# A change to a kernel

A Trainium2 kernel in raw Bass for eight cores. Each change is traced through the code before it is run; then its result is given, and at the end why.

## The inputs

From the reference program:

~~~python
D_MODEL = 1024
BATCH = 8
SEQ = 2048
DEPTH = 2
CHUNK = 64
N_MIXERS = 2
N_ATTN_LAYERS = (DEPTH + 1) // 2
N_LRU_LAYERS = DEPTH // 2
N_HEADS = 16
HEAD_DIM = D_MODEL // N_HEADS
LEFT_CHUNKS = 8
BAND_CHUNKS = LEFT_CHUNKS + 1
MAX_REL_DIST = 128
LRU_WIDTH = D_MODEL
LRU_BLOCKS = 16
LRU_BLOCK_W = LRU_WIDTH // LRU_BLOCKS
LRU_C = 8.0
CONV_WIDTH = 4
D_FF = 2816
NORM_EPS = 1e-6
MASK_VALUE = -1e30
kernel_name = "hybrid_chunked_attn_rglru_macaron"
def setup_inputs(seed: int = 0) -> dict:
    key = jax.random.key(seed)
    ks = jax.random.split(key, 24)
    na, nl = N_ATTN_LAYERS, N_LRU_LAYERS
    u = jax.random.uniform(ks[20], (nl, LRU_WIDTH), jnp.float32, minval=0.9, maxval=0.999)
    s_lam = u ** (1.0 / LRU_C)
    lam = jnp.log(s_lam) - jnp.log1p(-s_lam)
    return {
        "x": _normal(ks[0], (BATCH, SEQ, D_MODEL), 1.0),
        "norm_ffn_pre": 1.0 + _normal(ks[1], (DEPTH, D_MODEL), 0.1),
        "ffn_pre_w_in": _normal(ks[2], (DEPTH, D_MODEL, 2 * D_FF), D_MODEL ** -0.5),
        "ffn_pre_w_out": _normal(ks[3], (DEPTH, D_FF, D_MODEL), D_FF ** -0.5),
        "norm_mix": 1.0 + _normal(ks[4], (DEPTH, D_MODEL), 0.1),
        "norm_ffn_post": 1.0 + _normal(ks[5], (DEPTH, D_MODEL), 0.1),
        "ffn_post_w_in": _normal(ks[6], (DEPTH, D_MODEL, 2 * D_FF), D_MODEL ** -0.5),
        "ffn_post_w_out": _normal(ks[7], (DEPTH, D_FF, D_MODEL), D_FF ** -0.5),
        "attn_w_in": _normal(ks[8], (na, D_MODEL, 3 * D_MODEL), D_MODEL ** -0.5),
        "attn_q_gain": 1.0 + _normal(ks[9], (na, HEAD_DIM), 0.1),
        "attn_k_gain": 1.0 + _normal(ks[10], (na, HEAD_DIM), 0.1),
        "attn_rel_bias": _normal(ks[11], (na, N_HEADS, 2 * MAX_REL_DIST + 1), 0.5),
        "attn_w_out": _normal(ks[12], (na, D_MODEL, D_MODEL), D_MODEL ** -0.5),
        "lru_w_in": _normal(ks[13], (nl, D_MODEL, 2 * LRU_WIDTH), D_MODEL ** -0.5),
        "lru_conv_w": _normal(ks[14], (nl, CONV_WIDTH, LRU_WIDTH), CONV_WIDTH ** -0.5),
        "lru_conv_b": _normal(ks[15], (nl, LRU_WIDTH), 0.02),
        "lru_w_a": _normal(ks[16], (nl, LRU_BLOCKS, LRU_BLOCK_W, LRU_BLOCK_W), LRU_BLOCK_W ** -0.5),
        "lru_b_a": _normal(ks[17], (nl, LRU_WIDTH), 0.1),
        "lru_w_x": _normal(ks[18], (nl, LRU_BLOCKS, LRU_BLOCK_W, LRU_BLOCK_W), LRU_BLOCK_W ** -0.5),
        "lru_b_x": _normal(ks[19], (nl, LRU_WIDTH), 0.1),
        "lru_lambda": lam,
        "lru_w_out": _normal(ks[21], (nl, LRU_WIDTH, D_MODEL), LRU_WIDTH ** -0.5),
    }
~~~

## The kernel

This version passes the check below. Parts that the changes do not touch are left out, as marked.

~~~python
import contextlib
import numpy as np
import concourse.bass as bass
import concourse.mybir as mybir
from concourse.bass_utils import run_bass_kernel_spmd
F32 = mybir.dt.float32
BF16 = mybir.dt.bfloat16
AF = mybir.ActivationFunctionType
ALU = mybir.AluOpType
D = 1024
SEQ = 2048
NB = 8
NCH = 8
NT = 4
TT = 512
DFF = 2816
NF = 22
EPS = 1e-6
NHEAD = 16
GROUPS = [5, 5, 4, 4, 4]
GMAX = 5
ENGS = ("pe", "act", "dve", "pool", "sp")
class T:
    __slots__ = ("name", "last_w", "readers")
    def __init__(self, name=""):
        self.name = name
        self.last_w = None
        self.readers = []
class Op:
    __slots__ = ("eng", "fn", "idx", "deps", "needs_inc", "inc_val", "is_dma", "dma_sem_id", "dma_val")
    def __init__(self, eng, fn, is_dma=False):
        self.eng = eng
        self.fn = fn
        self.idx = -1
        self.deps = []
        self.needs_inc = False
        self.inc_val = 0
        self.is_dma = is_dma
        self.dma_sem_id = None
        self.dma_val = 0
class Prog:
    def __init__(self):
        self.ops = {e: [] for e in ENGS}
        self.pending = {e: [] for e in ENGS}
        self.dma_counts = []
    def new_dma_sem(self):
        self.dma_counts.append(0)
        return len(self.dma_counts) - 1
# ... lines 49 to 58 left out
        self.pending[op.eng] = []
# ... lines 60 to 73 left out
    def op(self, eng, fn, reads=(), writes=(), extra=()):
        self.pending[eng].extend(extra)
        return self._add(Op(eng, fn), list(reads), list(writes))
    def dma(self, eng, fn, sem_id, reads=(), writes=(), extra=()):
        op = Op(eng, fn, is_dma=True)
        op.dma_sem_id = sem_id
        self.dma_counts[sem_id] += 16
        op.dma_val = self.dma_counts[sem_id]
        self.pending[eng].extend(extra)
        return self._add(op, list(reads), list(writes))
    def barrier(self, engs=("pe", "act", "dve")):
        lasts = [self.ops[e][-1] for e in engs if self.ops[e]]
        for e in engs:
            self.pending[e].extend(lasts)
    def emit(self, nc, final_wait_ops=()):
# ... lines 89 to 100 left out
        with contextlib.ExitStack() as st:
            esem = {e: st.enter_context(nc.semaphore("s_" + e)) for e in ENGS}
            dsem = [st.enter_context(nc.semaphore("d_%d" % i)) for i in range(nd)]
            block = st.enter_context(nc.Block())
            def run(e, eng):
                waited_e = {x: 0 for x in ENGS}
                waited_d = [0] * nd
                for op in self.ops[e]:
                    waits = []
                    for d in op.deps:
# ... lines 111 to 114 left out
                        else:
                            if d.eng == e and e == "pe":
                                continue
                            if waited_e[d.eng] < d.inc_val:
                                waits.append((esem[d.eng], d.inc_val))
                                waited_e[d.eng] = d.inc_val
                    best = {}
                    for sem, val in waits:
                        k = id(sem)
                        if k not in best or best[k][1] < val:
                            best[k] = (sem, val)
                    waits = list(best.values())
                    embed = None
                    if waits and not op.is_dma:
                        embed = waits.pop()
                    for sem, val in waits:
                        eng.wait_ge(sem, val)
                    ins = op.fn(eng)
                    if embed is not None:
# ... lines 134 to 144 left out
            def _(eng):
                run("sp", eng)
            @block.tensor
            def _(eng):
                run("pe", eng)
            @block.scalar
            def _(eng):
                run("act", eng)
            @block.vector
            def _(eng):
                run("dve", eng)
            @block.gpsimd
            def _(eng):
                run("pool", eng)
CV_GAIN = 0
CV_QG = 48
CV_KG = 49
CV_CW = 50
CV_CB = 82
CV_BA = 90
CV_BX = 98
CV_LAM = 106
CV_C = 114
NCV = 130
DC_NEGC = 64
NDC = 80
class Builder:
    def __init__(self, n_sub=6):
        self.n_sub = n_sub
        self.nc = bass.Bass("TRN2", target_bir_lowering=False)
        self.P = Prog()
# ... lines 176 to 186 left out
        self.lwout_d = dt("lru_wout", [D, D], F32, kind="ExternalInput").ap()
# ... lines 188 to 190 left out
        self.arena_t = nc.alloc_sbuf_tensor("arena", [128, nbytes // 2], BF16)
        self.arena_bytes = nbytes
        self.off = 0
        self.pall = nc.alloc_psum_tensor("ps", [128, 8 * 512], F32)
        self.psum = [self.pall[:, i * 512:(i + 1) * 512] for i in range(8)]
        self.ps_t = [T("ps%d" % i) for i in range(8)]
        self.xT = self.alloc([128, NCH, SEQ], F32)
        self.x_t = [[T() for _ in range(NT)] for _ in range(NCH)]
        self.hT = self.alloc([128, NCH, SEQ], BF16)
        self.h_t = [[T() for _ in range(NT)] for _ in range(NCH)]
# ... lines 201 to 203 left out
        self.dc_t = T("dc")
# ... lines 205 to 207 left out
        self.rs2 = self.alloc([128, 2 * TT], F32)
        self.rs = [self.rs2[:, 0:TT], self.rs2[:, TT:2 * TT]]
        self.rs_t = [T(), T()]
# ... lines 211 to 215 left out
        self.WAflat = self.alloc([128, 3 * 3072], BF16)
        self.WA = [self.WAflat[:, i * 3072:(i + 1) * 3072] for i in range(3)]
        self.WA_t = [T() for _ in range(3)]
        self.WA_sem = [self.P.new_dma_sem() for _ in range(3)]
        self.NWB = 2 * GMAX
        self.WBflat = self.alloc([128, self.NWB * 1024], BF16)
        self.WBall = self.WBflat.rearrange("p (a b) -> p a b", a=self.NWB)
        self.WB_t = [T() for _ in range(self.NWB)]
        self.WB_sem = [self.P.new_dma_sem() for _ in range(self.NWB)]
        self.bias_sem = self.P.new_dma_sem()
        self.norm_done = set()
        self.arena_base = self.off
        self.sem_c = self.P.new_dma_sem()
        self.sem_x = [self.P.new_dma_sem() for _ in range(NCH)]
        self.sem_o = self.P.new_dma_sem()
        self.sem_misc = self.P.new_dma_sem()
        self.wa_cnt = 0
        self.out_ops = []
    def alloc(self, shape, dtype):
        esz = 4 if dtype == F32 else 2
        n = 1
        for s in shape[1:]:
            n *= s
        nb = n * esz
        off = self.off
        self.off = (off + nb + 63) // 64 * 64
        assert self.off <= self.arena_bytes, ("SBUF overflow", self.off, self.arena_bytes)
        v = self.arena_t[:, off // 2: off // 2 + nb // 2]
        if dtype == F32:
            v = v.bitcast(F32)
        if len(shape) == 3:
            v = v.rearrange("p (a b) -> p a b", a=shape[1])
        elif len(shape) == 4:
            v = v.rearrange("p (a b c) -> p a b c", a=shape[1], b=shape[2])
        return v
    def phase_begin(self):
        self.off = self.arena_base
        if getattr(self, "pre_norm_lasts", None):
            self.phase_lasts = self.pre_norm_lasts
            self.pre_norm_lasts = None
        else:
            self.phase_lasts = [self.P.ops[e][-1] for e in ("pe", "act", "dve") if self.P.ops[e]]
        for e in ("pe", "act", "dve"):
            self.P.pending[e].extend(self.phase_lasts)
    def mm(self, bank, out_ap, lhsT, rhs, start, stop, reads):
        self.P.op("pe", lambda e: e.matmul(out_ap, lhsT, rhs, start=start, stop=stop),
                  reads=reads, writes=[self.ps_t[bank]])
    def act(self, out, in_, func, reads, writes, scale=None, bias=None):
        kw = {}
        if scale is not None:
            kw["scale"] = scale
        if bias is not None:
            kw["bias"] = bias
        self.P.op("act", lambda e: e.activation(out=out, in_=in_, func=func, **kw), reads=reads, writes=writes)
    def stt(self, out, in0, scalar, in1, op0, op1, reads, writes):
        self.P.op("dve", lambda e: e.scalar_tensor_tensor(out=out, in0=in0, scalar=scalar, in1=in1, op0=op0, op1=op1),
                  reads=reads, writes=writes)
    def tt(self, out, in0, in1, op, reads, writes, eng="dve"):
        self.P.op(eng, lambda e: e.tensor_tensor(out=out, in0=in0, in1=in1, op=op), reads=reads, writes=writes)
    def ts(self, out, in0, s1, s2, op0, op1, reads, writes, eng="dve"):
        if op1 is None:
            self.P.op(eng, lambda e: e.tensor_scalar(out=out, in0=in0, scalar1=s1, scalar2=None, op0=op0),
                      reads=reads, writes=writes)
        else:
            self.P.op(eng, lambda e: e.tensor_scalar(out=out, in0=in0, scalar1=s1, scalar2=s2, op0=op0, op1=op1),
                      reads=reads, writes=writes)
    def cvcol(self, c, n=1):
        return self.cv[:, c:c + n]
    def dccol(self, c, n=1):
        return self.dc[:, c:c + n]
    def init(self):
        P = self.P
# ... lines 288 to 302 left out
        wr = [self.dc_t]
# ... lines 304 to 307 left out
        cl = self.dc[:, 8:16]
# ... lines 309 to 312 left out
        self.act(s0, s0, AF.Exp, rd, wr, scale=-1.0)
# ... lines 314 to 322 left out
        self.ts(self.dc[:, 16:24], cl, 0.5, None, ALU.mult, None, rd, wr)
        self.ts(self.dc[:, 24:32], self.cvcol(CV_BA, 8), 0.5, None, ALU.mult, None, rd, wr)
        self.ts(self.dc[:, 32:40], self.cvcol(CV_BX, 8), 0.5, None, ALU.mult, None, rd, wr)
    def rmsnorm_tile(self, n, t):
        if (n, t) in self.norm_done:
            return
        self.norm_done.add((n, t))
        NB_ = 6
        tsl = slice(t * TT, (t + 1) * TT)
        for c in range(NCH):
            k = self.sq_cnt % self.NSQ
            self.sq_cnt += 1
            self.act(self.sq[k], self.xT[:, c, tsl], AF.Square, [self.x_t[c][t]], [self.sq_t[k]])
            self.mm(NB_, self.psum[NB_], self.ones, self.sq[k], c == 0, c == NCH - 1,
                    [self.sq_t[k], self.const_t])
        r = self.rs_cnt % 2
        self.rs_cnt += 1
        self.act(self.rs[r], self.psum[NB_], AF.Ln, [self.ps_t[NB_]], [self.rs_t[r]], scale=1.0 / D, bias=EPS)
        RB = 7
        self.act(self.psum[RB], self.rs[r], AF.Exp, [self.rs_t[r]], [self.ps_t[RB]], scale=-0.5)
        for c in range(NCH):
            self.stt(self.hT[:, c, tsl], self.xT[:, c, tsl], self.cvcol(CV_GAIN + n * 8 + c), self.psum[RB],
                     ALU.mult, ALU.mult, [self.x_t[c][t], self.ps_t[RB], self.cv_t], [self.h_t[c][t]])
    def rmsnorm(self, n):
        for t in range(NT):
            self.rmsnorm_tile(n, t)
    def norm_part(self, n, t, c):
        if c == 0:
            if (n, t) in self.norm_done:
                self._np_skip = True
                return
            self._np_skip = False
            self.norm_done.add((n, t))
        if self._np_skip:
            return
        tsl = slice(t * TT, (t + 1) * TT)
        k = self.sq_cnt % self.NSQ
        self.sq_cnt += 1
        self.act(self.sq[k], self.xT[:, c, tsl], AF.Square, [self.x_t[c][t]], [self.sq_t[k]])
        self.mm(6, self.psum[6], self.ones, self.sq[k], c == 0, c == NCH - 1, [self.sq_t[k], self.const_t])
        if c == NCH - 1:
            r = self.rs_cnt % 2
            self.rs_cnt += 1
            self.act(self.rs[r], self.psum[6], AF.Ln, [self.ps_t[6]], [self.rs_t[r]], scale=1.0 / D, bias=EPS)
            RB = 7
            self.act(self.psum[RB], self.rs[r], AF.Exp, [self.rs_t[r]], [self.ps_t[RB]], scale=-0.5)
            for cc_ in range(NCH):
                self.stt(self.hT[:, cc_, tsl], self.xT[:, cc_, tsl], self.cvcol(CV_GAIN + n * 8 + cc_), self.psum[RB],
                         ALU.mult, ALU.mult, [self.x_t[cc_][t], self.ps_t[RB], self.cv_t], [self.h_t[cc_][t]])
    def tail_norm(self, t):
        nn = self.next_norm
        if nn is None:
            return
        if t == NT - 1:
            self.pre_norm_lasts = [self.P.ops[e][-1] for e in ("pe", "act", "dve") if self.P.ops[e]]
        if t >= 1:
            self.rmsnorm_tile(nn, t - 1)
        if t == NT - 1:
            self.rmsnorm_tile(nn, t)
    def ffn(self, fi, n):
        P = self.P
# ... lines 384 to 394 left out
        def load_win(j):
            s = self.wa_cnt % 3
            self.wa_cnt += 1
            wa_slot[j] = s
            P.dma("pool", lambda e: e.dma_start(out=self.WA[s][:, 0:2048], in_=self.fwin_d[fi, j], max_dma_last_dim=4096),
                  self.WA_sem[s], writes=[self.WA_t[s]])
        def load_wout(gi):
            for jl, j in enumerate(groups[gi]):
                s = (gi % 2) * GMAX + jl
                P.dma("pool", lambda e, s=s, j=j: e.dma_start(out=self.WBall[:, s, :], in_=self.fwout_d[fi, j * 128:(j + 1) * 128, :],
                                                                max_dma_last_dim=4096),
                      self.WB_sem[s], writes=[self.WB_t[s]])
        for j in range(3):
            load_win(j)
        first_phase = (fi == 0)
# ... lines 410 to 413 left out
        cnt = [0, 0]
# ... lines 415 to 455 left out
        for gi, grp in enumerate(groups):
# ... lines 457 to 461 left out
    def attention(self, n):
        P = self.P
# ... lines 464 to 480 left out
        E = [self.WBflat[:, j * 1024:(j + 1) * 1024].rearrange("p (h q) -> p h q", h=2) for j in (8, 9)]
# ... lines 482 to 484 left out
        NE = 3
        NV = 4
# ... lines 487 to 490 left out
        def load_pair(i):
            s = i % 3
            P.dma("pool", lambda e: e.dma_start(out=self.WA[s], in_=self.awin_d[i], max_dma_last_dim=4096),
                  self.WA_sem[s], writes=[self.WA_t[s]])
        def load_bias(i, extra=()):
            P.dma("sp", lambda e: e.dma_start(out=bsrc, in_=self.bias_d[i]), self.bias_sem, writes=[bs_t], extra=extra)
        def conv_bias(i):
            for hh in range(2):
                self.act(expB[i % 2][:, hh, :], bsrc[:, hh, :], AF.Exp, [bs_t, self.dc_t], [eb_t[i % 2]],
                         bias=self.dccol(DC_NEGC + 2 * i + hh))
            P.op("dve", lambda e: e.memset(expB[i % 2][64:128, :, 0:64], 0.0), writes=[eb_t[i % 2]])
            if i + 1 < 8:
                load_bias(i + 1)
        for i in range(3):
            load_pair(i)
        load_bias(0, extra=self.phase_lasts)
# ... lines 507 to 509 left out
        rs2 = self.rs2
        rs2v = rs2.rearrange("p (w q) -> p w q", w=2)
        def P1(p, t, which, bank, half=None):
            s = p % 3
            r = t % 2
# ... lines 515 to 586 left out
        out_w = [None] * 8
        out_wt = [None] * 8
        def load_out_w(i):
            if i < 6:
                dst = self.WBall[:, i, :]
                wt, sem = self.WB_t[i], self.WB_sem[i]
            else:
                dst = self.WA[2][:, (i - 6) * 1024:(i - 5) * 1024]
                wt, sem = self.WA_t[2], self.WA_sem[2]
            P.dma("pool", lambda e: e.dma_start(out=dst, in_=self.awout_d[i * 128:(i + 1) * 128, :], max_dma_last_dim=4096),
                  sem, writes=[wt])
            out_w[i] = dst
            out_wt[i] = wt
        def out_chunk(t, c, bank, half=None):
            tsl = slice(t * TT, (t + 1) * TT)
            for i in (range(8) if half is None else range(4 * half, 4 * half + 4)):
                self.mm(bank, self.psum[bank], out_w[i][:, c * 128:(c + 1) * 128], attnT[:, i, tsl], i == 0, i == 7,
                        [out_wt[i], at_t[i][t]])
            if half == 0:
                return
            self.tt(self.xT[:, c, tsl], self.psum[bank], self.xT[:, c, tsl], ALU.add,
                    [self.ps_t[bank], self.x_t[c][t]], [self.x_t[c][t]])
# ... lines 609 to 659 left out
        LA = 2
# ... lines 661 to 712 left out
                self.norm_part(self.next_norm, 0, c)
        for t in range(1, NT):
            self.tail_norm(t)
    def out_proj(self, w_d, yT, y_t, extra=()):
        P = self.P
        for i in range(8):
            P.dma("pool", lambda e, i=i: e.dma_start(out=self.WBall[:, i, :], in_=w_d[i * 128:(i + 1) * 128, :], max_dma_last_dim=4096),
                  self.WB_sem[i], writes=[self.WB_t[i]], extra=extra)
        cnt = 0
        for t in range(NT):
            tsl = slice(t * TT, (t + 1) * TT)
            for c in range(NCH):
                b = cnt % 2
                cnt += 1
                for i in range(8):
                    self.mm(b, self.psum[b], self.WBall[:, i, c * 128:(c + 1) * 128], yT[:, i, tsl], i == 0, i == 7,
                            [self.WB_t[i], y_t[i][t]])
                self.tt(self.xT[:, c, tsl], self.psum[b], self.xT[:, c, tsl], ALU.add,
                        [self.ps_t[b], self.x_t[c][t]], [self.x_t[c][t]])
                if self.next_norm is not None and t >= 1:
                    self.norm_part(self.next_norm, t - 1, c)
            self.tail_norm(t)
    def lru(self, n):
        P = self.P
        self.phase_begin()
        H = 2 * TT
        yT = self.alloc([128, NCH, SEQ], BF16)
        y_t = [[T() for _ in range(NT)] for _ in range(NCH)]
# ... lines 741 to 743 left out
        halo = [self.alloc([128, 4], F32) for _ in range(2)]
        halo_t = [T(), T()]
        carry = self.alloc([128, 4], F32)
        carry_t = T()
        names = ("xc", "tha", "thx", "Ab", "gw")
        bufs = [{}, {}]
        tts = [{}, {}]
        for j, nm in enumerate(names):
            bufs[0][nm] = self.alloc([128, H], F32)
            bufs[1][nm] = self.WBflat[:, j * 2 * H:(j + 1) * 2 * H].bitcast(F32)
            tts[0][nm] = T()
            tts[1][nm] = T()
        xc3 = [bufs[0]["xc"], bufs[1]["xc"], self.alloc([128, H], F32)]
        xc3_t = [tts[0]["xc"], tts[1]["xc"], T()]
        lbd = self.lbd_d.rearrange("p (c s m) -> p c s m", c=8, s=2)
        xb2 = self.pall[:, 0:2 * TT]
        g2 = self.pall[:, 2 * TT:4 * TT]
        ra2 = self.pall[:, 4 * TT:6 * TT]
        rx2 = self.pall[:, 6 * TT:8 * TT]
        XB, GB, RA, RX = [self.ps_t[0], self.ps_t[1]], [self.ps_t[2], self.ps_t[3]], [self.ps_t[4], self.ps_t[5]], [self.ps_t[6], self.ps_t[7]]
        def load_bd(c, extra=()):
            b = c % 2
            P.dma("sp", lambda e: e.dma_start(out=bd[b], in_=lbd[:, c, :, :]), bd_sem[b], writes=[bd_t[b]], extra=extra)
        def load_w(c):
            s = self.wa_cnt % 3
            self.wa_cnt += 1
            P.dma("pool", lambda e: e.dma_start(out=self.WA[s][:, 0:2048], in_=self.lwin_d[c], max_dma_last_dim=4096),
                  self.WA_sem[s], writes=[self.WA_t[s]])
            return s
        slots = {}
        for c in range(3):
            slots[c] = load_w(c)
        load_bd(0, extra=self.phase_lasts)
        load_bd(1, extra=self.phase_lasts)
        self.rmsnorm(n)
        units = [(c, m) for c in range(NCH) for m in range(2)]
        nu = len(units)
        xbv = [self.pall[:, 0:2 * TT], self.pall[:, 2 * TT:4 * TT]]
        XBT = [[self.ps_t[0], self.ps_t[1]], [self.ps_t[2], self.ps_t[3]]]
        g2 = self.pall[:, 4 * TT:6 * TT]
        GB = [self.ps_t[4], self.ps_t[5]]
        def XB(k):
            c, m = units[k]
            s = slots[c]
            w = self.WA[s][:, 0:2048].rearrange("p (k m) -> p k m", k=8)
            wt = self.WA_t[s]
            pb = 2 * (k % 2)
            for hf in range(2):
                t = 2 * m + hf
                tsl = slice(t * TT, (t + 1) * TT)
                for kc in range(NCH):
                    self.mm(pb + hf, self.psum[pb + hf], w[:, kc, 0:128], self.hT[:, kc, tsl], kc == 0, kc == NCH - 1,
                            [wt, self.h_t[kc][t]])
        def CONV(k):
            c, m = units[k]
            u = k % 2
            pu = (k - 1) % 2
            xb2 = xbv[k % 2]
            XBk = XBT[k % 2]
            cw = [self.cvcol(CV_CW + j * 8 + c) for j in range(4)]
            cb = self.cvcol(CV_CB + c)
            P.op("dve", lambda e: e.tensor_copy(out=halo[u][:, 0:3], in_=xb2[:, H - 3:H]), reads=XBk, writes=[halo_t[u]])
            xc = xc3[k % 3]
            xct = xc3_t[k % 3]
            self.ts(xc, xb2, cw[3], cb, ALU.mult, ALU.add, XBk + [self.cv_t], [xct])
            for j in (2, 1, 0):
                sh = 3 - j
                self.stt(xc[:, sh:H], xb2[:, 0:H - sh], cw[j], xc[:, sh:H], ALU.mult, ALU.add,
                         XBk + [self.cv_t, xct], [xct])
                if m > 0:
                    self.stt(xc[:, 0:sh], halo[pu][:, 3 - sh:3], cw[j], xc[:, 0:sh], ALU.mult, ALU.add,
                             [halo_t[pu], self.cv_t, xct], [xct])
        def G(k):
            c, m = units[k]
            u = k % 2
            B_, Tt = bufs[u], tts[u]
            xc = xc3[k % 3]
            xct = xc3_t[k % 3]
            b = c % 2
            hba = self.dccol(24 + c)
            hbx = self.dccol(32 + c)
            for hf in range(2):
                hs = slice(hf * TT, (hf + 1) * TT)
                self.mm(6, self.psum[6], bd[b][:, 0, :], xc[:, hs], True, True, [bd_t[b], xct])
                self.mm(7, self.psum[7], bd[b][:, 1, :], xc[:, hs], True, True, [bd_t[b], xct])
                self.act(B_["tha"][:, hs], self.psum[6], AF.Tanh, [self.ps_t[6], self.dc_t], [Tt["tha"]], scale=0.5, bias=hba)
                self.act(B_["thx"][:, hs], self.psum[7], AF.Tanh, [self.ps_t[7], self.dc_t], [Tt["thx"]], scale=0.5, bias=hbx)
            if m == 1 and c + 2 < NCH:
                load_bd(c + 2)
        def A2(k):
            c, m = units[k]
            s = slots[c]
            w = self.WA[s][:, 0:2048].rearrange("p (k m) -> p k m", k=8)
            wt = self.WA_t[s]
            for hf in range(2):
                t = 2 * m + hf
                tsl = slice(t * TT, (t + 1) * TT)
                for kc in range(NCH):
                    self.mm(4 + hf, self.psum[4 + hf], w[:, kc, 128:256], self.hT[:, kc, tsl], kc == 0, kc == NCH - 1,
                            [wt, self.h_t[kc][t]])
        def B_rest(k):
            c, m = units[k]
            u = k % 2
            B_, Tt = bufs[u], tts[u]
            cl = self.dccol(8 + c)
            hcl = self.dccol(16 + c)
            tha, Ab, gw = B_["tha"], B_["Ab"], B_["gw"]
            self.act(Ab, tha, AF.Exp, [Tt["tha"], self.dc_t], [Tt["Ab"]], scale=hcl, bias=hcl)
            self.act(tha, tha, AF.Exp, [Tt["tha"], self.dc_t], [Tt["tha"]], scale=cl, bias=cl)
            self.ts(tha, tha, 1.0, None, ALU.min, None, [Tt["tha"]], [Tt["tha"]])
            self.act(gw, g2, AF.Square, GB, [Tt["gw"]], scale=0.21145921)
            self.stt(gw, gw, 1.0, g2, ALU.add, ALU.mult, [Tt["gw"]] + GB, [Tt["gw"]])
            self.act(gw, gw, AF.Tanh, [Tt["gw"]], [Tt["gw"]], scale=0.7978845608)
            self.stt(gw, gw, 1.0, g2, ALU.add, ALU.mult, [Tt["gw"]] + GB, [Tt["gw"]])
            self.act(tha, tha, AF.Sqrt, [Tt["tha"]], [Tt["tha"]], scale=-0.0625, bias=0.0625)
        def C(k):
            c, m = units[k]
            u = k % 2
            B_, Tt = bufs[u], tts[u]
            tha, thx, Ab, gw = B_["tha"], B_["thx"], B_["Ab"], B_["gw"]
            xc = xc3[k % 3]
            xct = xc3_t[k % 3]
            self.ts(thx, thx, 1.0, 1.0, ALU.add, ALU.mult, [Tt["thx"]], [Tt["thx"]], eng="pool")
            self.tt(thx, thx, xc, ALU.mult, [Tt["thx"], xct], [Tt["thx"]], eng="pool")
            self.tt(thx, thx, tha, ALU.mult, [Tt["thx"], Tt["tha"]], [Tt["thx"]], eng="pool")
            if m == 0:
                P.op("dve", lambda e: e.tensor_tensor_scan(out=tha, data0=Ab, data1=thx, initial=0.0,
                                                           op0=ALU.mult, op1=ALU.add),
                     reads=[Tt["Ab"], Tt["thx"]], writes=[Tt["tha"]])
                P.op("dve", lambda e: e.tensor_copy(out=carry[:, 0:1], in_=tha[:, H - 1:H]), reads=[Tt["tha"]], writes=[carry_t])
            else:
                P.op("dve", lambda e: e.tensor_tensor_scan(out=tha, data0=Ab, data1=thx,
                                                           initial=carry[:, 0:1], op0=ALU.mult, op1=ALU.add),
                     reads=[Tt["Ab"], Tt["thx"], carry_t], writes=[Tt["tha"]])
            self.tt(yT[:, c, m * H:(m + 1) * H], gw, tha, ALU.mult, [Tt["gw"], Tt["tha"]],
                    [y_t[c][2 * m], y_t[c][2 * m + 1]], eng="pool")
        XB(0)
        CONV(0)
        G(0)
        A2(0)
        XB(1)
        CONV(1)
        XB(2)
        for k in range(nu):
            B_rest(k)
            if k + 1 < nu:
                G(k + 1)
                A2(k + 1)
            if k + 2 < nu:
                CONV(k + 2)
            if k + 3 < nu:
                XB(k + 3)
            C(k)
            if k + 1 < nu:
                c1, m1 = units[k + 1]
                if m1 == 1 and c1 + 3 < NCH:
                    slots[c1 + 3] = load_w(c1 + 3)
        lasts = [P.ops[e][-1] for e in ("pe", "act", "dve", "pool")]
        self.out_proj(self.lwout_d, yT, y_t, extra=lasts)
    def store_tile(self, c, t):
        tsl = slice(t * TT, (t + 1) * TT)
        op = self.P.dma("sp", lambda e: e.dma_start(out=self.out_d[c * 128:(c + 1) * 128, tsl], in_=self.xT[:, c, tsl]),
                        self.sem_o, reads=[self.x_t[c][t]])
        self.out_ops.append(op)
        self.stored.add((c, t))
    def finish(self):
        P = self.P
        for t in range(NT):
            for c in range(NCH):
                if (c, t) not in self.stored:
                    self.store_tile(c, t)
        for op in self.out_ops:
            op.dma_val = self.out_ops[-1].dma_val
        P.emit(self.nc, final_wait_ops=self.out_ops)
    def build(self):
        self.init()
        subs = [lambda: self.ffn(0, 0), lambda: self.attention(1), lambda: self.ffn(1, 2),
                lambda: self.ffn(2, 3), lambda: self.lru(4), lambda: self.ffn(3, 5)]
        self.stored = set()
        for k in range(self.n_sub):
            self.next_norm = (k + 1) if k + 1 < self.n_sub else None
            self.final_phase = (k == self.n_sub - 1)
            subs[k]()
        self.finish()
        return self.nc
def prep_shared(inp):
# ... lines 930 to 935 left out
    cvec[:, CV_QG] = np.tile(np.asarray(inp["attn_q_gain"][0], f32), 2)
    cvec[:, CV_KG] = np.tile(np.asarray(inp["attn_k_gain"][0], f32), 2)
# ... lines 938 to 944 left out
    def win_tiles(w):
        w = np.asarray(w, f32).reshape(8, 128, 2, NF, 128)
        return np.ascontiguousarray(w.transpose(3, 1, 0, 2, 4)).reshape(NF, 128, 2048)
# ... lines 948 to 974 left out
_NC_CACHE = {}
def get_nc(n_sub=6):
    if n_sub not in _NC_CACHE:
        _NC_CACHE[n_sub] = Builder(n_sub).build()
    return _NC_CACHE[n_sub]
def kernel(**inputs):
    x = np.asarray(inputs["x"], np.float32)
    shared = prep_shared(inputs)
    in_maps = []
    for b in range(NB):
        m = dict(shared)
        m["xT"] = np.ascontiguousarray(x[b].T)
        in_maps.append(m)
    nc = Builder(6).build()
    res = run_bass_kernel_spmd(nc, in_maps, core_ids=list(range(NB)))
    out = np.stack([np.ascontiguousarray(res.results[b]["outT"].T) for b in range(NB)])
    return out.astype(np.float32)
~~~

## The check

Each version is built for the chip and then run in the instruction-level simulator with its race detector on. The run must end, and the outputs must be finite and agree with the reference within bounds. A version can fail by a data race, a semaphore race, a deadlock, NaN or inf, wrong values, a read of memory that it has not written, or a refusal by the build. The simulator fills memory that was never written with NaN and refuses most reads of bytes that still belong to an earlier tile.

## Change 1, to the kernel above

~~~diff
--- before.py
+++ after.py
@@ -230,6 +230,7 @@
         self.sem_o = self.P.new_dma_sem()
         self.sem_misc = self.P.new_dma_sem()
         self.wa_cnt = 0
+        self.wb_extra = []
         self.out_ops = []
     def alloc(self, shape, dtype):
         esz = 4 if dtype == F32 else 2
@@ -323,11 +324,10 @@
         self.ts(self.dc[:, 16:24], cl, 0.5, None, ALU.mult, None, rd, wr)
         self.ts(self.dc[:, 24:32], self.cvcol(CV_BA, 8), 0.5, None, ALU.mult, None, rd, wr)
         self.ts(self.dc[:, 32:40], self.cvcol(CV_BX, 8), 0.5, None, ALU.mult, None, rd, wr)
-    def rmsnorm_tile(self, n, t):
+    def rmsnorm_tile(self, n, t, NB_=6, RB=7):
         if (n, t) in self.norm_done:
             return
         self.norm_done.add((n, t))
-        NB_ = 6
         tsl = slice(t * TT, (t + 1) * TT)
         for c in range(NCH):
             k = self.sq_cnt % self.NSQ
@@ -338,7 +338,6 @@
         r = self.rs_cnt % 2
         self.rs_cnt += 1
         self.act(self.rs[r], self.psum[NB_], AF.Ln, [self.ps_t[NB_]], [self.rs_t[r]], scale=1.0 / D, bias=EPS)
-        RB = 7
         self.act(self.psum[RB], self.rs[r], AF.Exp, [self.rs_t[r]], [self.ps_t[RB]], scale=-0.5)
         for c in range(NCH):
             self.stt(self.hT[:, c, tsl], self.xT[:, c, tsl], self.cvcol(CV_GAIN + n * 8 + c), self.psum[RB],
@@ -375,9 +374,9 @@
             return
         if t == NT - 1:
             self.pre_norm_lasts = [self.P.ops[e][-1] for e in ("pe", "act", "dve") if self.P.ops[e]]
-        if t >= 1:
+        if t >= 1 and not (nn == 4 and t == NT - 1):
             self.rmsnorm_tile(nn, t - 1)
-        if t == NT - 1:
+        if t == NT - 1 and nn != 4:
             self.rmsnorm_tile(nn, t)
     def ffn(self, fi, n):
         P = self.P
@@ -403,7 +402,7 @@
                 s = (gi % 2) * GMAX + jl
                 P.dma("pool", lambda e, s=s, j=j: e.dma_start(out=self.WBall[:, s, :], in_=self.fwout_d[fi, j * 128:(j + 1) * 128, :],
                                                                 max_dma_last_dim=4096),
-                      self.WB_sem[s], writes=[self.WB_t[s]])
+                      self.WB_sem[s], writes=[self.WB_t[s]], extra=self.wb_extra)
         for j in range(3):
             load_win(j)
         first_phase = (fi == 0)
@@ -713,28 +712,13 @@
                 self.norm_part(self.next_norm, 0, c)
         for t in range(1, NT):
             self.tail_norm(t)
-    def out_proj(self, w_d, yT, y_t, extra=()):
-        P = self.P
-        for i in range(8):
-            P.dma("pool", lambda e, i=i: e.dma_start(out=self.WBall[:, i, :], in_=w_d[i * 128:(i + 1) * 128, :], max_dma_last_dim=4096),
-                  self.WB_sem[i], writes=[self.WB_t[i]], extra=extra)
-        cnt = 0
-        for t in range(NT):
-            tsl = slice(t * TT, (t + 1) * TT)
-            for c in range(NCH):
-                b = cnt % 2
-                cnt += 1
-                for i in range(8):
-                    self.mm(b, self.psum[b], self.WBall[:, i, c * 128:(c + 1) * 128], yT[:, i, tsl], i == 0, i == 7,
-                            [self.WB_t[i], y_t[i][t]])
-                self.tt(self.xT[:, c, tsl], self.psum[b], self.xT[:, c, tsl], ALU.add,
-                        [self.ps_t[b], self.x_t[c][t]], [self.x_t[c][t]])
-                if self.next_norm is not None and t >= 1:
-                    self.norm_part(self.next_norm, t - 1, c)
-            self.tail_norm(t)
     def lru(self, n):
         P = self.P
-        self.phase_begin()
+        self.off = self.arena_base
+        self.pre_norm_lasts = None
+        self.phase_lasts = [P.ops["pe"][-1]]
+        for e in ("act", "dve"):
+            P.pending[e].extend(self.phase_lasts)
         H = 2 * TT
         yT = self.alloc([128, NCH, SEQ], BF16)
         y_t = [[T() for _ in range(NT)] for _ in range(NCH)]
@@ -745,161 +729,259 @@
         halo_t = [T(), T()]
         carry = self.alloc([128, 4], F32)
         carry_t = T()
-        names = ("xc", "tha", "thx", "Ab", "gw")
-        bufs = [{}, {}]
-        tts = [{}, {}]
-        for j, nm in enumerate(names):
-            bufs[0][nm] = self.alloc([128, H], F32)
-            bufs[1][nm] = self.WBflat[:, j * 2 * H:(j + 1) * 2 * H].bitcast(F32)
-            tts[0][nm] = T()
-            tts[1][nm] = T()
-        xc3 = [bufs[0]["xc"], bufs[1]["xc"], self.alloc([128, H], F32)]
-        xc3_t = [tts[0]["xc"], tts[1]["xc"], T()]
+        pool_ = [self.alloc([128, H], F32) for _ in range(8)]
+        pool_ += [self.WBflat[:, j * 2 * H:(j + 1) * 2 * H].bitcast(F32) for j in range(5)]
+        tails = self.WAflat.bitcast(F32).rearrange("p (s m) -> p s m", s=3)[:, 0:2, 1024:1536]
+        RING = {}
+        RING_t = {}
+        k0 = 0
+        for nm, cnt in (("xc", 2), ("Ab", 3), ("tha", 4), ("thx", 4)):
+            RING[nm] = pool_[k0:k0 + cnt]
+            RING_t[nm] = [T() for _ in range(cnt)]
+            k0 += cnt
+        gw = [self.rs2.rearrange("p (a b) -> p a b", a=2), tails]
+        gw_t = [self.rs_t, [T()]]
         lbd = self.lbd_d.rearrange("p (c s m) -> p c s m", c=8, s=2)
-        xb2 = self.pall[:, 0:2 * TT]
-        g2 = self.pall[:, 2 * TT:4 * TT]
-        ra2 = self.pall[:, 4 * TT:6 * TT]
-        rx2 = self.pall[:, 6 * TT:8 * TT]
-        XB, GB, RA, RX = [self.ps_t[0], self.ps_t[1]], [self.ps_t[2], self.ps_t[3]], [self.ps_t[4], self.ps_t[5]], [self.ps_t[6], self.ps_t[7]]
+        def buf(nm, k):
+            i = k % len(RING[nm])
+            return RING[nm][i], RING_t[nm][i]
         def load_bd(c, extra=()):
             b = c % 2
             P.dma("sp", lambda e: e.dma_start(out=bd[b], in_=lbd[:, c, :, :]), bd_sem[b], writes=[bd_t[b]], extra=extra)
+        slots = {}
         def load_w(c):
             s = self.wa_cnt % 3
             self.wa_cnt += 1
             P.dma("pool", lambda e: e.dma_start(out=self.WA[s][:, 0:2048], in_=self.lwin_d[c], max_dma_last_dim=4096),
                   self.WA_sem[s], writes=[self.WA_t[s]])
-            return s
-        slots = {}
+            slots[c] = s
         for c in range(3):
-            slots[c] = load_w(c)
+            load_w(c)
         load_bd(0, extra=self.phase_lasts)
         load_bd(1, extra=self.phase_lasts)
-        self.rmsnorm(n)
         units = [(c, m) for c in range(NCH) for m in range(2)]
         nu = len(units)
-        xbv = [self.pall[:, 0:2 * TT], self.pall[:, 2 * TT:4 * TT]]
-        XBT = [[self.ps_t[0], self.ps_t[1]], [self.ps_t[2], self.ps_t[3]]]
-        g2 = self.pall[:, 4 * TT:6 * TT]
-        GB = [self.ps_t[4], self.ps_t[5]]
-        def XB(k):
+        xb2 = self.pall[:, 0:2 * TT]
+        XBk = [self.ps_t[0], self.ps_t[1]]
+        g2 = [self.pall[:, (2 + 2 * j) * TT:(4 + 2 * j) * TT].rearrange("p (a b) -> p a b", a=2) for j in range(2)]
+        GB = [self.ps_t[2:4], self.ps_t[4:6]]
+        def proj(k, col, pb, halves=(0, 1)):
             c, m = units[k]
             s = slots[c]
             w = self.WA[s][:, 0:2048].rearrange("p (k m) -> p k m", k=8)
             wt = self.WA_t[s]
-            pb = 2 * (k % 2)
-            for hf in range(2):
+            for hf in halves:
                 t = 2 * m + hf
                 tsl = slice(t * TT, (t + 1) * TT)
                 for kc in range(NCH):
-                    self.mm(pb + hf, self.psum[pb + hf], w[:, kc, 0:128], self.hT[:, kc, tsl], kc == 0, kc == NCH - 1,
+                    self.mm(pb + hf, self.psum[pb + hf], w[:, kc, col:col + 128], self.hT[:, kc, tsl], kc == 0, kc == NCH - 1,
                             [wt, self.h_t[kc][t]])
+        def XB(k, halves=(0, 1)):
+            proj(k, 0, 0, halves)
+        def GM(k, halves=(0, 1)):
+            proj(k, 128, 2 + 2 * (k % 2), halves)
+        def GELU(k):
+            i = k % 2
+            self.act(gw[i], g2[i], AF.Gelu_apprx_tanh, GB[i], gw_t[i])
         def CONV(k):
             c, m = units[k]
             u = k % 2
             pu = (k - 1) % 2
-            xb2 = xbv[k % 2]
-            XBk = XBT[k % 2]
             cw = [self.cvcol(CV_CW + j * 8 + c) for j in range(4)]
             cb = self.cvcol(CV_CB + c)
-            P.op("dve", lambda e: e.tensor_copy(out=halo[u][:, 0:3], in_=xb2[:, H - 3:H]), reads=XBk, writes=[halo_t[u]])
-            xc = xc3[k % 3]
-            xct = xc3_t[k % 3]
+            xc, xct = buf("xc", k)
             self.ts(xc, xb2, cw[3], cb, ALU.mult, ALU.add, XBk + [self.cv_t], [xct])
             for j in (2, 1, 0):
                 sh = 3 - j
                 self.stt(xc[:, sh:H], xb2[:, 0:H - sh], cw[j], xc[:, sh:H], ALU.mult, ALU.add,
                          XBk + [self.cv_t, xct], [xct])
-                if m > 0:
+            if m == 0:
+                P.op("dve", lambda e: e.tensor_copy(out=halo[u][:, 0:3], in_=xb2[:, H - 3:H]), reads=XBk, writes=[halo_t[u]])
+            else:
+                for j in (2, 1, 0):
+                    sh = 3 - j
                     self.stt(xc[:, 0:sh], halo[pu][:, 3 - sh:3], cw[j], xc[:, 0:sh], ALU.mult, ALU.add,
                              [halo_t[pu], self.cv_t, xct], [xct])
-        def G(k):
+        def BD(k, halves=(0, 1)):
             c, m = units[k]
-            u = k % 2
-            B_, Tt = bufs[u], tts[u]
-            xc = xc3[k % 3]
-            xct = xc3_t[k % 3]
+            xc, xct = buf("xc", k)
+            tha, that = buf("tha", k)
+            thx, thxt = buf("thx", k)
             b = c % 2
             hba = self.dccol(24 + c)
             hbx = self.dccol(32 + c)
-            for hf in range(2):
+            for hf in halves:
                 hs = slice(hf * TT, (hf + 1) * TT)
                 self.mm(6, self.psum[6], bd[b][:, 0, :], xc[:, hs], True, True, [bd_t[b], xct])
                 self.mm(7, self.psum[7], bd[b][:, 1, :], xc[:, hs], True, True, [bd_t[b], xct])
-                self.act(B_["tha"][:, hs], self.psum[6], AF.Tanh, [self.ps_t[6], self.dc_t], [Tt["tha"]], scale=0.5, bias=hba)
-                self.act(B_["thx"][:, hs], self.psum[7], AF.Tanh, [self.ps_t[7], self.dc_t], [Tt["thx"]], scale=0.5, bias=hbx)
-            if m == 1 and c + 2 < NCH:
+                self.act(tha[:, hs], self.psum[6], AF.Tanh, [self.ps_t[6], self.dc_t], [that], scale=0.5, bias=hba)
+                self.act(thx[:, hs], self.psum[7], AF.Tanh, [self.ps_t[7], self.dc_t], [thxt], scale=0.5, bias=hbx)
+            if m == 1 and 1 in halves and c + 2 < NCH:
                 load_bd(c + 2)
-        def A2(k):
+        def EXP2(k):
             c, m = units[k]
-            s = slots[c]
-            w = self.WA[s][:, 0:2048].rearrange("p (k m) -> p k m", k=8)
-            wt = self.WA_t[s]
-            for hf in range(2):
-                t = 2 * m + hf
-                tsl = slice(t * TT, (t + 1) * TT)
-                for kc in range(NCH):
-                    self.mm(4 + hf, self.psum[4 + hf], w[:, kc, 128:256], self.hT[:, kc, tsl], kc == 0, kc == NCH - 1,
-                            [wt, self.h_t[kc][t]])
-        def B_rest(k):
+            tha, that = buf("tha", k)
+            Ab, Abt = buf("Ab", k)
+            cl = self.dccol(8 + c)
+            self.act(Ab, tha, AF.Exp, [that, self.dc_t], [Abt], scale=cl, bias=cl)
+        def EXP1(k):
             c, m = units[k]
-            u = k % 2
-            B_, Tt = bufs[u], tts[u]
-            cl = self.dccol(8 + c)
+            tha, that = buf("tha", k)
             hcl = self.dccol(16 + c)
-            tha, Ab, gw = B_["tha"], B_["Ab"], B_["gw"]
-            self.act(Ab, tha, AF.Exp, [Tt["tha"], self.dc_t], [Tt["Ab"]], scale=hcl, bias=hcl)
-            self.act(tha, tha, AF.Exp, [Tt["tha"], self.dc_t], [Tt["tha"]], scale=cl, bias=cl)
-            self.ts(tha, tha, 1.0, None, ALU.min, None, [Tt["tha"]], [Tt["tha"]])
-            self.act(gw, g2, AF.Square, GB, [Tt["gw"]], scale=0.21145921)
-            self.stt(gw, gw, 1.0, g2, ALU.add, ALU.mult, [Tt["gw"]] + GB, [Tt["gw"]])
-            self.act(gw, gw, AF.Tanh, [Tt["gw"]], [Tt["gw"]], scale=0.7978845608)
-            self.stt(gw, gw, 1.0, g2, ALU.add, ALU.mult, [Tt["gw"]] + GB, [Tt["gw"]])
-            self.act(tha, tha, AF.Sqrt, [Tt["tha"]], [Tt["tha"]], scale=-0.0625, bias=0.0625)
-        def C(k):
+            self.act(tha, tha, AF.Exp, [that, self.dc_t], [that], scale=hcl, bias=hcl)
+        def MIN(k):
+            Ab, Abt = buf("Ab", k)
+            self.ts(Ab, Ab, 1.0, None, ALU.min, None, [Abt], [Abt])
+        def SQ(k):
+            Ab, Abt = buf("Ab", k)
+            self.act(Ab, Ab, AF.Sqrt, [Abt], [Abt], scale=-0.25, bias=0.25)
+        def MUL1(k):
+            xc, xct = buf("xc", k)
+            thx, thxt = buf("thx", k)
+            self.ts(thx, thx, 1.0, 1.0, ALU.add, ALU.mult, [thxt], [thxt], eng="pool")
+            self.tt(thx, thx, xc, ALU.mult, [thxt, xct], [thxt], eng="pool")
+        def MUL2(k):
+            Ab, Abt = buf("Ab", k)
+            thx, thxt = buf("thx", k)
+            self.tt(thx, thx, Ab, ALU.mult, [thxt, Abt], [thxt], eng="pool")
+        def SCAN(k):
             c, m = units[k]
-            u = k % 2
-            B_, Tt = bufs[u], tts[u]
-            tha, thx, Ab, gw = B_["tha"], B_["thx"], B_["Ab"], B_["gw"]
-            xc = xc3[k % 3]
-            xct = xc3_t[k % 3]
-            self.ts(thx, thx, 1.0, 1.0, ALU.add, ALU.mult, [Tt["thx"]], [Tt["thx"]], eng="pool")
-            self.tt(thx, thx, xc, ALU.mult, [Tt["thx"], xct], [Tt["thx"]], eng="pool")
-            self.tt(thx, thx, tha, ALU.mult, [Tt["thx"], Tt["tha"]], [Tt["thx"]], eng="pool")
+            tha, that = buf("tha", k)
+            thx, thxt = buf("thx", k)
+            hb, hbt = buf("Ab", k)
             if m == 0:
-                P.op("dve", lambda e: e.tensor_tensor_scan(out=tha, data0=Ab, data1=thx, initial=0.0,
+                P.op("dve", lambda e: e.tensor_tensor_scan(out=hb, data0=tha, data1=thx, initial=0.0,
                                                            op0=ALU.mult, op1=ALU.add),
-                     reads=[Tt["Ab"], Tt["thx"]], writes=[Tt["tha"]])
-                P.op("dve", lambda e: e.tensor_copy(out=carry[:, 0:1], in_=tha[:, H - 1:H]), reads=[Tt["tha"]], writes=[carry_t])
+                     reads=[that, thxt], writes=[hbt])
+                P.op("dve", lambda e: e.tensor_copy(out=carry[:, 0:1], in_=hb[:, H - 1:H]), reads=[hbt], writes=[carry_t])
             else:
-                P.op("dve", lambda e: e.tensor_tensor_scan(out=tha, data0=Ab, data1=thx,
+                P.op("dve", lambda e: e.tensor_tensor_scan(out=hb, data0=tha, data1=thx,
                                                            initial=carry[:, 0:1], op0=ALU.mult, op1=ALU.add),
-                     reads=[Tt["Ab"], Tt["thx"], carry_t], writes=[Tt["tha"]])
-            self.tt(yT[:, c, m * H:(m + 1) * H], gw, tha, ALU.mult, [Tt["gw"], Tt["tha"]],
+                     reads=[that, thxt, carry_t], writes=[hbt])
+        def Y(k):
+            c, m = units[k]
+            hb, hbt = buf("Ab", k)
+            i = k % 2
+            self.tt(yT[:, c, m * H:(m + 1) * H].rearrange("p (a b) -> p a b", a=2), gw[i],
+                    hb.rearrange("p (a b) -> p a b", a=2), ALU.mult, gw_t[i] + [hbt],
                     [y_t[c][2 * m], y_t[c][2 * m + 1]], eng="pool")
         XB(0)
+        GM(0)
         CONV(0)
-        G(0)
-        A2(0)
+        self.rmsnorm_tile(n, 3, 4, 5)
+        BD(0)
+        GM(1, (0,))
         XB(1)
-        CONV(1)
-        XB(2)
-        for k in range(nu):
-            B_rest(k)
-            if k + 1 < nu:
-                G(k + 1)
-                A2(k + 1)
-            if k + 2 < nu:
-                CONV(k + 2)
-            if k + 3 < nu:
-                XB(k + 3)
-            C(k)
-            if k + 1 < nu:
-                c1, m1 = units[k + 1]
-                if m1 == 1 and c1 + 3 < NCH:
-                    slots[c1 + 3] = load_w(c1 + 3)
-        lasts = [P.ops[e][-1] for e in ("pe", "act", "dve", "pool")]
-        self.out_proj(self.lwout_d, yT, y_t, extra=lasts)
+        GM(1, (1,))
+        out_w = [None] * 8
+        out_wt = [T() for _ in range(8)]
+        xr, xrt = buf("thx", 12)
+        tr, trt = buf("thx", 13)
+        w2, w0 = self.WA[2][:, 0:2048], self.WA[0][:, 0:2048]
+        homes = [(self.WAflat[:, 8192:9216], None), (w2[:, 0:1024], self.WA_t[2]), (w2[:, 1024:2048], self.WA_t[2]),
+                 (w0[:, 0:1024], self.WA_t[0]), (w0[:, 1024:2048], self.WA_t[0])]
+        homes += [(xr.bitcast(BF16)[:, 0:1024], xrt), (xr.bitcast(BF16)[:, 1024:2048], xrt), (tr.bitcast(BF16)[:, 0:1024], trt)]
+        osem = [P.new_dma_sem() for _ in range(5)]
+        def load_out(rows, sem):
+            grp = []
+            for i in rows:
+                ap, tr_ = homes[i]
+                dst = ap
+                out_w[i] = dst
+                wr = [out_wt[i]]
+                ex = list(self.phase_lasts)
+                if tr_ is not None:
+                    ex += ([tr_.last_w] if tr_.last_w is not None else []) + list(tr_.readers)
+                grp.append(P.dma("pool", lambda e, dst=dst, i=i: e.dma_start(out=dst, in_=self.lwout_d[i * 128:(i + 1) * 128, :], max_dma_last_dim=4096),
+                                 osem[sem], writes=wr, extra=ex))
+            for op in grp:
+                op.dma_val = grp[-1].dma_val
+        def omm(t, c, bank, rng):
+            tsl = slice(t * TT, (t + 1) * TT)
+            for i in rng:
+                self.mm(bank, self.psum[bank], out_w[i][:, c * 128:(c + 1) * 128], yT[:, i, tsl], i == 0, i == 7,
+                        [out_wt[i], y_t[i][t]])
+        def oadd(t, c, bank):
+            tsl = slice(t * TT, (t + 1) * TT)
+            self.tt(self.xT[:, c, tsl], self.psum[bank], self.xT[:, c, tsl], ALU.add,
+                    [self.ps_t[bank], self.x_t[c][t]], [self.x_t[c][t]])
+        for c in range(NCH + 1):
+            u0, u1 = 2 * c, 2 * c + 1
+            if c > 0:
+                GELU(u0 - 2)
+            if 0 < c < NCH:
+                BD(u0)
+            if c > 1:
+                GM(u0 - 1, (1,))
+            if c > 0:
+                GELU(u0 - 1)
+                if c + 2 < NCH:
+                    load_w(c + 2)
+            if c == NCH:
+                break
+            if c == 0:
+                load_out((0,), 0)
+            CONV(u1)
+            if c > 0:
+                SCAN(u0 - 2)
+            BD(u1)
+            MUL1(u0)
+            if c > 0:
+                Y(u0 - 2)
+                SCAN(u0 - 1)
+            MUL1(u1)
+            if c > 0:
+                Y(u0 - 1)
+            if c == NCH - 1:
+                load_out((3, 4), 2)
+            EXP2(u0)
+            EXP2(u1)
+            MIN(u0)
+            EXP1(u0)
+            EXP1(u1)
+            if c + 1 < NCH:
+                XB(u0 + 2)
+                CONV(u0 + 2)
+            MIN(u1)
+            if c > 0:
+                GM(u0)
+                GM(u1, (0,))
+            if c + 1 < NCH:
+                XB(u1 + 2)
+            SQ(u0)
+            MUL2(u0)
+            SQ(u1)
+            MUL2(u1)
+            if c == NCH - 2:
+                load_out((1, 2), 1)
+            if c == NCH - 1:
+                load_out((5, 6), 3)
+                load_out((7,), 4)
+        k0, k1 = nu - 2, nu - 1
+        obank = [0, 1, 6, 7, 2, 3, 4, 5]
+        for c in range(8):
+            omm(0, c, obank[c], range(0, 7))
+        SCAN(k0)
+        Y(k0)
+        SCAN(k1)
+        Y(k1)
+        for c in range(8):
+            omm(0, c, obank[c], range(7, 8))
+            oadd(0, c, obank[c])
+        self.wa_cnt = 10
+        self.wb_extra = [P.ops[e][-1] for e in ("act", "dve", "pool")]
+        cnt = 0
+        for t in range(NT):
+            for c in range(NCH):
+                if t == 0:
+                    continue
+                bank = cnt % 4
+                cnt += 1
+                omm(t, c, bank, range(8))
+                oadd(t, c, bank)
+                if self.next_norm is not None and t >= 1:
+                    self.norm_part(self.next_norm, t - 1, c)
+            self.tail_norm(t)
     def store_tile(self, c, t):
         tsl = slice(t * TT, (t + 1) * TT)
         op = self.P.dma("sp", lambda e: e.dma_start(out=self.out_d[c * 128:(c + 1) * 128, tsl], in_=self.xT[:, c, tsl]),
~~~

### Trace

1. The hunks, in order.
   - `__init__`: adds `wb_extra = []`.
   - `rmsnorm_tile`: its banks become parameters `NB_=6, RB=7`.
   - `tail_norm`: for `nn == 4` at `t == 3` neither tile 2 nor tile 3 is normalised.
   - `load_wout`: gains `extra=self.wb_extra`; `load_win` is unchanged.
   - `out_proj`: removed.
   - `lru` start: `phase_begin` is replaced by a wait on the last PE op, for act and dve.
   - `lru` buffers: eight arena and five `WBflat` buffers form rings xc 2, Ab 3, tha 4, thx 4; gw uses `rs2` and the WA tails.
   - `lru` banks: XB 0-1, gate 2-3 or 4-5, BD 6-7.
   - `lru` body: Gelu replaces the Square/Tanh chain, and the loop runs over chunks.
   - Output weights: they go to `homes` in WA and thx, with new `out_wt` and five `osem`.
   - End: `wa_cnt = 10`, `wb_extra` is set, and t = 1..3 are projected.

2. Space. Eight buffers of 4096 bytes replace six, a growth of 8192 bytes. `nbytes`, sq and bd are in lines left out, so the total cannot be formed. `WBflat` has 10 * 1024 bf16 elements, exactly five pieces of 2048. Ring counts 2+3+4+4 = 13 = 8+5.

3. Is tile 2 normalised before `GM(1, (0,))` reads it? `tail_norm(3)` skips it for nn = 4, and `lru` calls only `rmsnorm_tile(n, 3, 4, 5)`. The removed `out_proj` ran `norm_part(t - 1, c)` inside its loop; whether ffn does the same is in lines left out. This remains open, since wrong values would follow only if ffn does not.

4. Does the lighter entry wait protect the reused arena? Act and dve wait for the last PE op. An ffn intermediate that feeds a later PE matmul is ordered through that matmul, but the ffn body is partly left out. Pool first writes thx in `MUL1`, which reads `thxt` last written by act in `BD`, so pool is ordered behind act.

5. WA tails. With s=3 and m=1536 in fp32, `[:, 0:2, 1024:1536]` is bf16 columns 2048..3071 of slots 0 and 1. `load_w` writes `[:, 0:2048]`. Home 0 at 8192:9216 is slot 2's columns 2048..3071. These three pieces are disjoint from each other and from the loads.

6. Arithmetic. Before, gw = 2*gelu, the root carried 0.25 and thx+1 carried 2, giving product 1. Now gelu carries 1, the root carries sqrt(0.25) = 0.5 and thx+1 carries 2, again product 1. `EXP2` writes Ab with cl before `EXP1` overwrites tha with hcl, so both read the tanh. `SCAN` takes data0=tha and writes into Ab after `MUL2` has read it.

7. First trip, c = 0. XB(0) and GM(0) fill banks 0-3. The norm of tile 3 uses banks 4 and 5 through `ps_t`. GM(1,(0,)) writes bank 4 behind the Ln read, and XB(1) writes 0-1 behind CONV(0). `MUL1(0)` comes before CONV(2), so xc ring index 0 is free. GELU(0) at c = 1 writes `rs2` under `rs_t`, which also orders it behind the norm's use of rs.

8. Middle trip, c = 4: units 8 and 9. GELU(6) reads banks 2-3 before GM(8) rewrites them. GM(7,(1,)) fills bank 5, then GELU(7) reads 4-5. `load_w(6)` follows the last GM read of chunk 3, in the same slot. SCAN and Y of 6 and 7 precede EXP2(8) and EXP2(9). Ab indices are 8%3 = 2 and 9%3 = 0, while 6 and 7 held 0 and 1; index 0 is rewritten after Y(6), and `Abt` orders that.

9. Last trips. Taking 22 window loads per ffn, three ffns leave wa_cnt a multiple of 3, so chunks 5, 6, 7 sit in slots 2, 0, 1. `load_out((1, 2))` at c = 6 takes the readers of `WA_t[2]`, whose last matmul for chunk 5 was GM(11,(1,)) at the head of c = 6. `load_out((3, 4))` at c = 7 follows GM(13,(1,)) in slot 0. thx(12) and thx(13) are ring indices 0 and 1, last read by SCAN(12) and SCAN(13) early in c = 7, before `load_out((5, 6))`. Overwriting the old data is ordered.

10. Who protects the new weights after that? `load_out` records only `wr = [out_wt[i]]`; `tr_` supplies waits in `extra` but is not written or read. `omm` reads `[out_wt[i], y_t[i][t]]`. Thus neither `WA_t[2]`, `WA_t[0]` nor any `WB_t` learns of the output DMAs or of the out-projection matmuls. The old loop did register them: `[self.WB_t[i], y_t[i][t]]`.

11. The next sub-kernel is ffn(3, 5). It runs `for j in range(3): load_win(j)` with `wa_cnt = 10`, so slots are 10%3 = 1, 11%3 = 2, 12%3 = 0. Each is `P.dma("pool", ... out=self.WA[s][:, 0:2048] ..., writes=[self.WA_t[s]])` with no extra. For slot 2 the recorded readers are chunk 5's matmuls, long finished. The bytes written are `w2`, which hold out rows 1 and 2; slot 0 holds rows 3 and 4.

12. Does pool's queue hold these DMAs back until the projection ends? Pool's last op in lru is Y(15). The t = 1..3 loop issues only PE, act and dve ops, and no pool op. The first load_win, slot 1, waits for chunk 7's projections, not for any `omm`. The printed `phase_begin` adds pending waits only for `("pe", "act", "dve")`. The ffn prologue is partly left out, so a hidden pool wait cannot be excluded. No printed line orders the slot 2 DMA against the 24 tile-channel groups of t = 1..3, each reading `out_w[1]` and `out_w[2]`.

13. The WB side. thx index 0 is pool_[9], `WBflat[2048:4096]`, that is WB slots 2 and 3; thx index 1 is slots 4 and 5. Rows 5, 6 and 7 therefore lie in WB slots 2, 3 and 4. `load_wout(0)` writes slots 0..4 with `WB_t[s]` plus `wb_extra`, which is the last act, dve and pool op right after `oadd(0, 7)`. That covers t = 0, but not the PE reads of t = 1..3. This is the same missing order, a second time.

14. Could the semaphores order it by other means? The Trainium skill's "DMA: Bandwidth & Descriptors" page says that the ordering an author has is a wait on completion, and that DMA engines do not wait on semaphores themselves. The issuing pool sequencer would have to wait for PE's reads, directly or through another engine that waited for them, and no printed dependency makes it do so for t = 1..3. PE's own reads wait for `osem`, which orders the old load, not the overwrite.

15. Remaining places. `carry` and `halo` keep their tokens. `osem` values are raised within a group before its matmuls are built. The operands of Y and GELU have equal two-part shapes, and pool touches SBUF only. No wait cycle appears in the printed issue order.

16. Weighing. Forecast: the detector reports ffn(3)'s window load into WA slot 2, or slot 0, against the out-projection matmuls reading rows 1-4, with the `load_wout` overwrite of rows 5-7 behind it. The order is missing whatever the timing. Tile 2's normalisation and the space total depend on lines left out and rank below it. Wrong values could accompany the race, but the unordered access is met first.

Verdict before the run: it fails with a data race (chance of passing: 10 in 100).

### Result

The version failed with a data race.

~~~text
RaceCondition: Single-core race (core 0)
WRITE(arena) without proper synchronization with prior op READ(arena) which is PE instruction #9762, but this WRITE is only synchronized with PE instructions through #9760. The current op is SDMA packets on SWDGE queue 0 (qPoolDynamic) engines 0,1,2,3,4,5,6,7,8,9,10,11,12,13,14,15 (#165 on engine 0).
Prior Instruction I-10092 :  PE Matmult wait:S[s_pool]>=81 out=[dt.float32@ps_set:[[4096, 128], [1, 512]]] in=[dt.bfloat16@arena_set+74432:[[106368, 128], [1, 512]], dt.bfloat16@arena_set+59072:[[106368, 128], [1, 128]]] start_tensor_calc=False stop_tensor_calc=False tile_size=(128, 128) tile_position=(0, 0)  update:S[s_pe]++1
Current Instruction I-18606 :  PL DMACopy out=[dt.bfloat16@arena_set+59072:[[106368, 128], [1024, 2], [1, 1024]]] in=[dt.float32@ffn_win_set+17563648:[[2048, 128], [1024, 2], [1, 1024]]] queue=qPoolDynamic mode=Copy oob_is_err=True cce_op=AluOpType.bypass single_packet=False ant_dge_precooked=False  update:S[d_2]+=16
~~~

## Trying a fix

Steps 10 to 13 found it. The write at +59072 through d_2 is `load_win` into WA slot 2; read #9762 is `omm`'s row 1 at t = 0, c = 0. `omm` must register its reads on the WA and WB tokens that both ffn loaders write.

~~~diff
--- before.py
+++ after.py
@@ -883,4 +883,6 @@
         homes += [(xr.bitcast(BF16)[:, 0:1024], xrt), (xr.bitcast(BF16)[:, 1024:2048], xrt), (tr.bitcast(BF16)[:, 0:1024], trt)]
         osem = [P.new_dma_sem() for _ in range(5)]
+        hold = [[], [self.WA_t[2]], [self.WA_t[2]], [self.WA_t[0]], [self.WA_t[0]],
+                [self.WB_t[2]], [self.WB_t[3]], [self.WB_t[4]]]
         def load_out(rows, sem):
             grp = []
@@ -901,5 +903,5 @@
             for i in rng:
                 self.mm(bank, self.psum[bank], out_w[i][:, c * 128:(c + 1) * 128], yT[:, i, tsl], i == 0, i == 7,
-                        [out_wt[i], y_t[i][t]])
+                        [out_wt[i], y_t[i][t]] + hold[i])
         def oadd(t, c, bank):
             tsl = slice(t * TT, (t + 1) * TT)
~~~

Each `omm` now becomes a reader of the slot it occupies, so `load_win` and `load_wout` must wait for the last projection matmul there. The extra reads wait only for old loads already finished, and Pool holds nothing PE needs after Y(15), so no cycle is expected. No space or semaphore is added. The main risk is step 3: if no left-out line normalises tile 2, wrong values now show. Chance of passing: 75 in 100.

The patched version passed the check.

The run confirms that no reported race remains and that tile 2 and the space total held; nothing was run on a chip. The patch cures the fault; its `WB_t` half was not tested alone. It gives up more than the unsafe overlap: Pool issues in order, so loads queued behind the held slot 2 load, such as `load_wout(0)` into WB slots 0 and 1, which hold no out rows, now wait too. Corrections: "must register" is too strong, since loader waits would also do; "Each `omm`" holds for rows 1 to 7 only, since row 0, with empty `hold[0]`, lies in slot 2's tail, which `load_win` does not write; "nothing PE needs" holds only for the projection, as ffn(3) needs Pool's loads.

## Why change 1 failed

The deciding rule is the code's: dependencies come from the tokens and from `extra`, so one of these loaders is held behind a reader only if the reader is covered by what is recorded on the token it writes (the reader itself or a later instruction of its engine), by its `extra`, or by an earlier wait on Pool's queue. For the slot 2 load none of the three covered `omm`: the message shows the queue's waits reaching only PE #9760. Before the change, `out_proj` read its weights under `WB_t[i]`, and in `lru` the WA slots held only chunk weights read under `WA_t`. A chip could be harmed too, because DMAs do not wait on semaphores and nothing held the issuing queue while PE still needed the weights.

The trace in hindsight. Steps 10 to 12 decided it. Step 12 names only "the 24 tile-channel groups of t = 1..3"; the unordered WA reads are all 32 groups, and the reported one belongs to the first. The limit to t = 1..3 holds for the WB side in step 13, where `wb_extra` covers t = 0. That second fault was neither reported nor run alone. Steps 2 to 4 rested partly on left-out lines; the patched version keeps the buffers, the tile 2 skip and the lighter entry wait, so its pass settles them in the simulator. Step 12's doubt about a hidden pool wait is settled by the message.

To carry over. When weights move into a buffer borrowed from another owner, check that the buffer's next loader is ordered after every read of them, through the token it writes, through its `extra`, or through an earlier wait on its queue. Waiting on the token's old readers before the load protects only the earlier contents.
